# Start-up of the block: constants, first RMS norm of x, column vectors and the first weight splits, re-divided among Pool, ACT, DVE and PE with finer semaphores

A Trainium2 kernel in raw Bass, reviewed for correctness before it was run.

## The reference

~~~python
import jax, jax.numpy as jnp
from jax import lax
import numpy as np
D_MODEL = 2048
BATCH = 1
SEQ = 256
DEPTH = 1
RMS_EPS = 1e-6
ATTN_HEADS = 16
ATTN_HEAD_DIM = 128
Q_LORA = 512
KV_LORA = 256
IDX_HEADS = 16
IDX_DIM = 64
INDEX_TOPK = 256
Q_BLOCK = 128
SSM_EXPAND = 2
SSM_INNER = SSM_EXPAND * D_MODEL
SSM_HEAD_DIM = 64
SSM_HEADS = SSM_INNER // SSM_HEAD_DIM
SSM_GROUPS = 8
SSM_HEADS_PER_GROUP = SSM_HEADS // SSM_GROUPS
SSM_STATE = 128
SSM_CONV = 4
SSM_CONV_DIM = SSM_INNER + 2 * SSM_GROUPS * SSM_STATE
SSM_CHUNK = 256
PEER_HEADS = 8
PEER_NKEYS = 128
PEER_EXPERTS = PEER_NKEYS * PEER_NKEYS
PEER_KEY_DIM = 128
PEER_TOPK = 16
PEER_BLOCK = 128
IN_WIDTHS = (Q_LORA, KV_LORA, IDX_DIM, IDX_HEADS, SSM_INNER, SSM_CONV_DIM, SSM_HEADS, D_MODEL, D_MODEL)
IN_WIDTH = sum(IN_WIDTHS)
IN_OFFSETS = tuple(int(o) for o in np.cumsum(IN_WIDTHS)[:-1])
kernel_name = "hybrid_dsa_mamba2_peer_block"
def rms_norm(x, g):
    xf = x.astype(jnp.float32)
    y = xf * lax.rsqrt(jnp.mean(xf * xf, axis=-1, keepdims=True) + RMS_EPS)
    return (y * g.astype(jnp.float32)).astype(x.dtype)
def to_blocks(a, blk):
    b, s = a.shape[:2]
    return a.reshape(b, s // blk, blk, *a.shape[2:]).swapaxes(0, 1)
def from_blocks(a):
    nb, b, blk = a.shape[:3]
    return a.swapaxes(0, 1).reshape(b, nb * blk, *a.shape[3:])
def sparse_attention(q, k, v, q_idx, k_idx, w_idx):
    b, s = q.shape[:2]
    k_top = min(INDEX_TOPK, s // 4)
    n_blk = s // Q_BLOCK
    s_pos = jnp.arange(s)
    scale = ATTN_HEAD_DIM ** -0.5
    idx_scale = IDX_DIM ** -0.5
    def block(args):
        t0, qb, qib, wib = args
        t_pos = t0 + jnp.arange(Q_BLOCK)
        logits = jnp.einsum('bqhd,bsd->bqhs', qib, k_idx)
        score = jnp.einsum('bqhs,bqh->bqs', jax.nn.relu(logits), wib).astype(jnp.float32) * idx_scale
        causal = s_pos[None, :] <= t_pos[:, None]
        score = jnp.where(causal[None], score, -jnp.inf)
        _, sel = lax.top_k(score, k_top)
        kg = jax.vmap(lambda kk, ii: kk[ii])(k, sel)
        vg = jax.vmap(lambda vv, ii: vv[ii])(v, sel)
        att = jnp.einsum('bqhd,bqkhd->bqhk', qb, kg).astype(jnp.float32) * scale
        valid = sel <= t_pos[None, :, None]
        att = jnp.where(valid[:, :, None, :], att, -jnp.inf)
        p = jax.nn.softmax(att, axis=-1).astype(vg.dtype)
        return jnp.einsum('bqhk,bqkhd->bqhd', p, vg)
    t0s = jnp.arange(n_blk) * Q_BLOCK
    out = lax.map(block, (t0s, to_blocks(q, Q_BLOCK), to_blocks(q_idx, Q_BLOCK), to_blocks(w_idx, Q_BLOCK)))
    return from_blocks(out)
def ssd_scan(xs, dt, a_neg, bm, cm):
    b, s = xs.shape[:2]
    pad = (-s) % SSM_CHUNK
    n_c = (s + pad) // SSM_CHUNK
    def chunks(a):
        a = jnp.pad(a, [(0, 0), (0, pad)] + [(0, 0)] * (a.ndim - 2))
        return a.reshape(b, n_c, SSM_CHUNK, *a.shape[2:]).swapaxes(0, 1)
    causal = jnp.tril(jnp.ones((SSM_CHUNK, SSM_CHUNK), bool))
    def step(state, inp):
        xc, dtc, bc, cc = inp
        cum = jnp.cumsum(dtc * a_neg, axis=1)
        diff = cum[:, :, None, :] - cum[:, None, :, :]
        decay = jnp.exp(jnp.where(causal[None, :, :, None], diff, -jnp.inf))
        cb = jnp.repeat(jnp.einsum('btgn,bsgn->btsg', cc, bc), SSM_HEADS_PER_GROUP, axis=-1)
        y_intra = jnp.einsum('btsh,bshp->bthp', cb * decay * dtc[:, None, :, :], xc)
        ch = jnp.repeat(cc, SSM_HEADS_PER_GROUP, axis=2)
        bh = jnp.repeat(bc, SSM_HEADS_PER_GROUP, axis=2)
        y_inter = jnp.einsum('bthn,bhpn->bthp', ch, state) * jnp.exp(cum)[..., None]
        w_end = jnp.exp(cum[:, -1:, :] - cum) * dtc
        new_state = state * jnp.exp(cum[:, -1, :])[:, :, None, None] + jnp.einsum('bsh,bshn,bshp->bhpn', w_end, bh, xc)
        return new_state, y_intra + y_inter
    state0 = jnp.zeros((b, SSM_HEADS, SSM_HEAD_DIM, SSM_STATE), jnp.float32)
    _, y = lax.scan(step, state0, (chunks(xs), chunks(dt), chunks(bm), chunks(cm)))
    return y.swapaxes(0, 1).reshape(b, n_c * SSM_CHUNK, SSM_HEADS, SSM_HEAD_DIM)[:, :s]
def mamba2_mixer(z, xbc, dt_raw, conv_w, conv_b, dt_bias, a_log, d_skip, g_ssm):
    b, s = z.shape[:2]
    xbc = lax.conv_general_dilated(xbc, conv_w[:, None, :], window_strides=(1,), padding=[(SSM_CONV - 1, 0)],
                                   dimension_numbers=('NWC', 'WIO', 'NWC'), feature_group_count=SSM_CONV_DIM) + conv_b
    xbc = jax.nn.silu(xbc)
    xs, bm, cm = jnp.split(xbc, [SSM_INNER, SSM_INNER + SSM_GROUPS * SSM_STATE], axis=-1)
    xs = xs.reshape(b, s, SSM_HEADS, SSM_HEAD_DIM).astype(jnp.float32)
    bm = bm.reshape(b, s, SSM_GROUPS, SSM_STATE).astype(jnp.float32)
    cm = cm.reshape(b, s, SSM_GROUPS, SSM_STATE).astype(jnp.float32)
    dt = jax.nn.softplus(dt_raw.astype(jnp.float32) + dt_bias.astype(jnp.float32))
    a_neg = -jnp.exp(a_log.astype(jnp.float32))
    y = ssd_scan(xs, dt, a_neg, bm, cm)
    y = y + d_skip.astype(jnp.float32)[:, None] * xs
    y = y.reshape(b, s, SSM_INNER) * jax.nn.silu(z.astype(jnp.float32))
    yg = y.reshape(b, s, SSM_GROUPS, SSM_INNER // SSM_GROUPS)
    yg = yg * lax.rsqrt(jnp.mean(yg * yg, axis=-1, keepdims=True) + RMS_EPS)
    y = yg.reshape(b, s, SSM_INNER) * g_ssm.astype(jnp.float32)
    return y.astype(z.dtype)
def peer_ffn(h, w_peer_q, peer_keys, peer_u, peer_v):
    b, s, _ = h.shape
    q = (h @ w_peer_q).reshape(b, s, PEER_HEADS, 2, PEER_KEY_DIM)
    sc = jnp.einsum('bshcd,hckd->bshck', q, peer_keys).astype(jnp.float32)
    s1, i1 = lax.top_k(sc[..., 0, :], PEER_TOPK)
    s2, i2 = lax.top_k(sc[..., 1, :], PEER_TOPK)
    cand_s = (s1[..., :, None] + s2[..., None, :]).reshape(b, s, PEER_HEADS, PEER_TOPK * PEER_TOPK)
    cand_i = (i1[..., :, None] * PEER_NKEYS + i2[..., None, :]).reshape(b, s, PEER_HEADS, PEER_TOPK * PEER_TOPK)
    top_s, pos = lax.top_k(cand_s, PEER_TOPK)
    eid = jnp.take_along_axis(cand_i, pos, axis=-1)
    gate = jax.nn.softmax(top_s, axis=-1).astype(h.dtype)
    def block(args):
        hb, eb, gb = args
        u = peer_u[eb]
        act = jax.nn.gelu(jnp.einsum('bthkd,btd->bthk', u, hb), approximate=False)
        vv = peer_v[eb]
        return jnp.einsum('bthk,bthkd->btd', gb * act, vv)
    out = lax.map(block, (to_blocks(h, PEER_BLOCK), to_blocks(eid, PEER_BLOCK), to_blocks(gate, PEER_BLOCK)))
    return from_blocks(out)
def hybrid_layer(x, g_norm1, w_in, g_cq, g_ckv, w_uq, w_ukv, g_qn, g_kn, w_iq, w_o_attn,
                 conv_w, conv_b, dt_bias, a_log, d_skip, g_ssm, w_o_ssm, w_out,
                 g_norm2, w_peer_q, peer_keys, peer_u, peer_v):
    b, s, _ = x.shape
    h = rms_norm(x, g_norm1)
    proj = h @ w_in
    c_q, c_kv, k_idx, w_idx, z, xbc, dt_raw, gate_a, gate_b = jnp.split(proj, IN_OFFSETS, axis=-1)
    cq = rms_norm(c_q, g_cq)
    ckv = rms_norm(c_kv, g_ckv)
    q = rms_norm((cq @ w_uq).reshape(b, s, ATTN_HEADS, ATTN_HEAD_DIM), g_qn)
    kv = (ckv @ w_ukv).reshape(b, s, ATTN_HEADS, 2 * ATTN_HEAD_DIM)
    k = rms_norm(kv[..., :ATTN_HEAD_DIM], g_kn)
    v = kv[..., ATTN_HEAD_DIM:]
    q_idx = (cq @ w_iq).reshape(b, s, IDX_HEADS, IDX_DIM)
    attn = sparse_attention(q, k, v, q_idx, k_idx, w_idx * IDX_HEADS ** -0.5)
    y_a = attn.reshape(b, s, ATTN_HEADS * ATTN_HEAD_DIM) @ w_o_attn
    y_b = mamba2_mixer(z, xbc, dt_raw, conv_w, conv_b, dt_bias, a_log, d_skip, g_ssm) @ w_o_ssm
    mixed = jax.nn.sigmoid(gate_a) * y_a + jax.nn.sigmoid(gate_b) * y_b
    x = x + mixed @ w_out
    x = x + peer_ffn(rms_norm(x, g_norm2), w_peer_q, peer_keys, peer_u, peer_v)
    return x
def setup_inputs(seed: int = 0) -> dict:
    key = jax.random.key(seed)
    ks = jax.random.split(key, 26)
    L = DEPTH
    f32 = jnp.float32
    def nrm(k, shape, fan_in):
        return jax.random.normal(k, shape, f32) * (fan_in ** -0.5)
    def gain(k, n):
        return 1.0 + 0.02 * jax.random.normal(k, (L, n), f32)
    dt0 = jnp.exp(jax.random.uniform(ks[13], (L, SSM_HEADS), f32, minval=float(np.log(1e-3)), maxval=float(np.log(1e-1))))
    return {
        "x": jax.random.normal(ks[0], (BATCH, SEQ, D_MODEL), f32),
        "g_norm1": gain(ks[1], D_MODEL),
        "w_in": nrm(ks[2], (L, D_MODEL, IN_WIDTH), D_MODEL),
        "g_cq": gain(ks[3], Q_LORA),
        "g_ckv": gain(ks[4], KV_LORA),
        "w_uq": nrm(ks[5], (L, Q_LORA, ATTN_HEADS * ATTN_HEAD_DIM), Q_LORA),
        "w_ukv": nrm(ks[6], (L, KV_LORA, ATTN_HEADS * 2 * ATTN_HEAD_DIM), KV_LORA),
        "g_qn": gain(ks[7], ATTN_HEAD_DIM),
        "g_kn": gain(ks[8], ATTN_HEAD_DIM),
        "w_iq": nrm(ks[9], (L, Q_LORA, IDX_HEADS * IDX_DIM), Q_LORA),
        "w_o_attn": nrm(ks[10], (L, ATTN_HEADS * ATTN_HEAD_DIM, D_MODEL), ATTN_HEADS * ATTN_HEAD_DIM),
        "conv_w": nrm(ks[11], (L, SSM_CONV, SSM_CONV_DIM), SSM_CONV),
        "conv_b": 0.02 * jax.random.normal(ks[12], (L, SSM_CONV_DIM), f32),
        "dt_bias": dt0 + jnp.log(-jnp.expm1(-dt0)),
        "a_log": jnp.log(jax.random.uniform(ks[14], (L, SSM_HEADS), f32, minval=1.0, maxval=16.0)),
        "d_skip": 1.0 + 0.1 * jax.random.normal(ks[15], (L, SSM_HEADS), f32),
        "g_ssm": gain(ks[16], SSM_INNER),
        "w_o_ssm": nrm(ks[17], (L, SSM_INNER, D_MODEL), SSM_INNER),
        "w_out": nrm(ks[18], (L, D_MODEL, D_MODEL), D_MODEL),
        "g_norm2": gain(ks[19], D_MODEL),
        "w_peer_q": nrm(ks[20], (L, D_MODEL, PEER_HEADS * 2 * PEER_KEY_DIM), D_MODEL),
        "peer_keys": nrm(ks[21], (L, PEER_HEADS, 2, PEER_NKEYS, PEER_KEY_DIM), PEER_KEY_DIM),
        "peer_u": nrm(ks[22], (L, PEER_EXPERTS, D_MODEL), D_MODEL),
        "peer_v": nrm(ks[23], (L, PEER_EXPERTS, D_MODEL), PEER_HEADS),
    }
def reference(x, g_norm1, w_in, g_cq, g_ckv, w_uq, w_ukv, g_qn, g_kn, w_iq, w_o_attn,
              conv_w, conv_b, dt_bias, a_log, d_skip, g_ssm, w_o_ssm, w_out,
              g_norm2, w_peer_q, peer_keys, peer_u, peer_v):
    for layer in range(DEPTH):
        x = hybrid_layer(x, g_norm1[layer], w_in[layer], g_cq[layer], g_ckv[layer], w_uq[layer], w_ukv[layer],
                         g_qn[layer], g_kn[layer], w_iq[layer], w_o_attn[layer],
                         conv_w[layer], conv_b[layer], dt_bias[layer], a_log[layer], d_skip[layer], g_ssm[layer],
                         w_o_ssm[layer], w_out[layer], g_norm2[layer], w_peer_q[layer], peer_keys[layer],
                         peer_u[layer], peer_v[layer])
    return x
_drawn_inputs = setup_inputs
def setup_inputs(seed=0):
    import zlib
    import numpy as np
    out = dict(_drawn_inputs(seed))
    spreads = {}
    factors = {'g_cq': 3.142,
     'g_ckv': 5.605,
     'g_qn': 6.281,
     'g_kn': 7.519,
     'g_ssm': 16.726,
     'conv_b': 3.958,
     'g_norm2': 7.468}
    for name, (base, spread) in spreads.items():
        noise = np.random.default_rng([zlib.crc32(name.encode()), seed]).standard_normal(out[name].shape)
        drawn = base * np.exp(spread * noise) if base else spread * noise
        out[name] = __import__('jax').numpy.asarray(drawn.astype(out[name].dtype))
    for name, factor in factors.items():
        out[name] = (out[name] * factor).astype(out[name].dtype)
    return out
~~~

## The kernel before

This version passed the check below.

Parts that the change does not touch are left out, as marked.

~~~python
from contextlib import ExitStack
import concourse.bass as bass
from concourse import mybir
ALU = mybir.AluOpType
ACT = mybir.ActivationFunctionType
AX = mybir.AxisListType
F32 = mybir.dt.float32
F32R = mybir.dt.float32r
I32 = mybir.dt.int32
BF16 = mybir.dt.bfloat16
U32 = mybir.dt.uint32
P = 128
BANK = 512
PIECE_KC = 2
RING = 4
AHEAD = RING - 1
U_RING = 4
V_SLOTS = 7
V_RING = V_SLOTS + 1
GROUP = 32
DOT_SCALE = 2.0 ** -12
DENSE = 32
SIDE = 1
EARLY_HEADS = 2
EARLY_KEYS = 16
DENSE_HEAD = 16
DENSE_TAIL = 8
TURN = 4
HOT = 8
HOT_RING = 4
CHUNK = 16
LANES = P // DENSE
NEG = -1.0e30
FAR = 3.0e38
TAKEN = -3.4e38
EPS = 1e-6
RSQRT_MAGIC = float(0x5F3759DF)
# ... lines 38 to 56 left out
def hybrid_block(nc, x, g_norm1, w_in, g_cq, g_ckv, w_uq, w_ukv, g_qn, g_kn, w_iq, w_o_attn,
                 conv_w, conv_b, dt_bias, a_log, d_skip, g_ssm, w_o_ssm, w_out,
                 g_norm2, w_peer_q, peer_keys, peer_u, peer_v, out):
    T, D = x.shape[1], x.shape[2]
    NT = T // P
    KC = D // P
    QL, KVL = g_cq.shape[1], g_ckv.shape[1]
    HD = g_qn.shape[1]
    HEADS = w_uq.shape[2] // HD
    IDXH = 16
    IDXD = w_iq.shape[2] // IDXH
    TOPK = T // 4
    SH = dt_bias.shape[1]
    INNER = g_ssm.shape[1]
    SG = 8
    GH = SH // SG
    SHD = INNER // SH
    CONVD = conv_w.shape[2]
    CC = CONVD // P
    XC = INNER // P
    TAPS = conv_w.shape[1]
    PH = peer_keys.shape[1]
    NK = peer_keys.shape[3]
    PK = 16
# ... lines 81 to 90 left out
    KP = KC // PIECE_KC
# ... lines 92 to 95 left out
    J = 4
    J_P = 2 + 2 + KP
    n_ya = n_attn + (J - 1) * J_P + 4
    n_ssm = n_ya + 4 * KP
    YA_EARLY = 2 * (J - 1)
    YA_ORDER = [(b, k) for ks in (range(YA_EARLY), range(YA_EARLY, KP)) for b in range(2) for k in ks]
    YA_ORDER += [(b, k) for b in (2, 3) for k in range(KP)]
    G_P = 4 * KP
# ... lines 104 to 129 left out
    COLS = 5 * CC + KC + XC + (QL + KVL) // P + 2 + KC
# ... lines 131 to 217 left out
    cum_dram = nc.dram_tensor("cum_dram", (SG, GH * T), F32, kind="Internal").ap()
    UNITS = NT * PH
# ... lines 220 to 260 left out
    EXPERTS = NK * NK
    PICKS = PH * PK
    x1_dram = nc.dram_tensor("x1_dram", (T, D), F32, kind="Internal").ap()
# ... lines 264 to 340 left out
    with ExitStack() as ctx:
        def sem(name):
            return ctx.enter_context(nc.semaphore(name))
        acc = [ctx.enter_context(nc.psum_tensor(f"acc{i}", [P, 2, BANK], F32)) for i in "AB"]
        A, B = acc
        small = ctx.enter_context(nc.psum_tensor("small", [P, 2, BANK], F32))
        pair_d = ctx.enter_context(nc.psum_tensor("pair_d", [P, 2, BANK], F32))
        raw_landed = [sem(f"raw_landed{i}") for i in range(RING)]
        hi_split = sem("hi_split")
        lo_split = sem("lo_split")
        w_used = sem("w_used")
        acc_free_act = sem("acc_free_act")
        acc_free_dve = sem("acc_free_dve")
        small_full = sem("small_full")
        small_free_act = sem("small_free_act")
        small_free_dve = sem("small_free_dve")
        turned_hi = sem("turned_hi")
        rows_landed = sem("rows_landed")
        x_landed = [sem(f"x_landed{t}") for t in range(NT)]
        steps_landed = sem("steps_landed")
        consts = sem("consts")
        pool_step = sem("pool_step")
        dve_step = sem("dve_step")
        dve_passed = sem("dve_passed")
        pool_passed = sem("pool_passed")
        x_squared = sem("x_squared")
        x_rstd = sem("x_rstd")
        xn_ready = sem("xn_ready")
        squared = sem("squared")
        sp_in = sem("sp_in")
        sp_exp = sem("sp_exp")
        qi_split = sem("qi_split")
        da_ready = sem("da_ready")
        da_hi = sem("da_hi")
        da_lo = sem("da_lo")
        relu_used = sem("relu_used")
        conv_g_ready = sem("conv_g_ready")
        conv_biased = sem("conv_biased")
        conv_done = sem("conv_done")
        conv_act = sem("conv_act")
        sq_used = sem("sq_used")
        qn_ready = sem("qn_ready")
        masked = sem("masked")
# ... lines 384 to 455 left out
        J_AD = 3
        J_U, J_ACT, J_DVE = 12, 4, 8
        sf_act_j, sf_dve_j = IDXH, U_first + 4 + 1
        U_ssm = U_attn + J * J_U
        G_U, G_ACT, G_DVE = 4, 2, 2
        sf_act_g, sf_dve_g = sf_act_j + J * J_ACT, sf_dve_j + J * J_DVE
        U_late = U_ssm + SG * G_U
        sf_act_l, sf_dve_l = sf_act_g + SG * G_ACT, sf_dve_g + SG * G_DVE
        T_j = 8 + 3
        T_g = T_j + J * 2
        T_l = T_g + SG * 2
        af_dve_j, af_act_j = 4, 2
        af_dve_y, af_act_y = af_dve_j + J * J_AD - 1, af_act_j + 3 * J
        af_dve_g, af_act_g = af_dve_y, af_act_y + 4
        af_dve_l, af_act_l = af_dve_g + 5 * SG, af_act_g + 2 * SG
        N_CONSTS = 3
        CQ_AT = (4, 5)
        BC0_AT = (4, 9, 14)
        POOL_SPLITS = KP + 3
        FIRST_TOP = KP
        TOP_TICKS = 6
        X1_AT = (4, 5)
        SCORES_AT = 0
        FAVOR_AT = 3
        LEAD = PK + 3
        def top_units(u):
            return range(2 * u, 2 * u + 2) if u < 8 else range(0)
        def last_top(u):
            return top_units(u) and top_units(u)[-1] == UNITS - 1
        V_IN_U = PK * (UNITS - 1)
        U_EARLY, U_LATE = U_RING, U_RING + 1
        U_EARLY_FROM, U_EARLY_TO, U_LATE_FROM = PK, 100, 131
        U_EARLY_BLOCK = DENSE_HEAD + DENSE_TAIL
# ... lines 489 to 500 left out
        U_EARLY_LAST = max(i for i in range(U_EARLY_TO) if u_place[i] == U_EARLY)
# ... lines 502 to 506 left out
        FIRST_V_AT = (PK - 3, PK - 1)
        V_PAIRS = V_IN_U - 4
# ... lines 509 to 514 left out
        V_EARLY, V_LATE = V_RING, V_RING + 1
        V_LATE_FROM = 120
# ... lines 517 to 535 left out
        U_TURNS = D // (TURN * P)
        CHUNKS = T // CHUNK
        HOTS = CHUNK // HOT
        U_AT, PICKS_AT, CHUNKS_AT, DENSE_V_AT = 1, 27, 28, 36
        MERGE_DOT, GATE_DOT, WEIGH_DOT = 149, 132, 137
        CHUNKS_EACH = 2
# ... lines 542 to 587 left out
        def _(sp):
# ... lines 589 to 600 left out
            def gate_block(n, local, g):
                for j in range(KP):
                    slot = (local + j) % RING
                    sp.wait_ge(lo_split, n + j - RING + 1)
                    half = BANK // 2
                    for b in range(2):
# ... lines 607 to 676 left out
            sp.wait_ge(merged, 4)
            sp.dma_start(out[0, 0:P, :], x1_back[:, :]).then_inc(stored, 16)
            for c in range(4):
                cols = slice(c * BANK, (c + 1) * BANK)
                sp.wait_ge(merged, 4 + c + 1)
                sp.dma_start(out[0, P:2 * P, cols], dense_raw[:, 0, cols]).then_inc(stored, 16)
            sp.wait_ge(stored, 16 * 5)
        @block.gpsimd
        def _(pool):
            steps = Steps(pool, pool_step)
            def select(t, pattern, base, channel, fill):
                steps.wait()
                return pool.affine_select(out=t, in_=t, pattern=pattern, compare_op=ALU.is_ge, fill=fill,
                                          base=base, channel_multiplier=channel)
            steps.mark(pool.memset(ident[:, :], 0.0))
            steps.mark(pool.memset(tri[:, :], 1.0))
            steps.mark(pool.memset(ones[:, :], 1.0))
            steps.mark(pool.memset(causal[:, :, :], FAR))
            steps.mark(pool.memset(keep_c[:, :], 0.0))
            steps.mark(pool.memset(past[:, :], FAR))
            steps.mark(pool.iota(iota_i[:, :], pattern=[[1, PK]], base=0, channel_multiplier=0))
            steps.wait()
            steps.mark(pool.affine_select(out=ident[:, :], in_=ident[:, :], compare_op=ALU.not_equal, fill=1.0,
                                          base=0, pattern=[[-1, P]], channel_multiplier=1))
            steps.mark(select(tri[:, :], [[1, P]], 0, -1, 0.0))
            for t in range(NT):
                steps.mark(select(causal[:, t, :], [[-1, T]], t * P, 1, -FAR))
            steps.mark(select(keep_c[:, 0:P], [[-1, P]], 0, 1, NEG))
            steps.mark(select(keep_c[:, P:3 * P], [[-1, T]], P, 1, NEG))
            for b in (0, 2):
                steps.mark(select(past[:, b * P:(b + 1) * P], [[1, P]], 0, -1, NEG))
            steps.mark(pool.tensor_copy(iota16[:, :], iota_i[:, :]))
            steps.wait()
            for i, t in enumerate((tri, ones, ones)):
                pool.tensor_copy(cum_rhs0[:, i, :], t[:, :]).then_inc(consts, 1)
            taps = columns[:, 0:(TAPS + 1) * CC].rearrange("p (k c) -> p k c", c=CC)
            pool.wait_ge(small_free_dve, 1)
            pool.tensor_copy(conv_g[:, :, :], taps[:, :, XC:XC + 4]).then_inc(conv_g_ready, 1)
            pool.wait_ge(lo_split, n_bc0)
            for n in range(n_bc0, n_bc0 + POOL_SPLITS):
                slot = n % RING
                pool.wait_ge(hi_split, n + 1)
                pool.tensor_tensor(w_lo[:, slot, :, :], w_raw[:, slot, :, :], w_hi[:, slot, :, :].bitcast(F32),
                                   ALU.subtract).then_inc(lo_split, 1)
            with pool.Fori(0, J - 1) as j:
                pool.wait_ge(acc_free_dve, j * J_AD + af_dve_j)
                pool.tensor_copy(conv_g[:, :, :], taps[:, :, bass.ds(j * 4 + (XC + 4), 4)]).then_inc(conv_g_ready, 1)
            pool.wait_ge(steps_landed, 48)
            pool.wait_ge(da_lo, 1)
            pool.wait_ge(small_free_dve, sf_dve_j)
            steps.mark(pool.tensor_copy(per_head[:, 4, :], steps_bc[:, 2, :]))
            steps.wait()
            pool.wait_ge(conv_act, 4)
            pool.wait_ge(acc_free_act, af_act_g)
# ... lines 731 to 733 left out
            with pool.Fori(0, SG) as g:
                pool.wait_ge(small_free_dve, g * G_DVE + sf_dve_g)
                pool.dma_start(cum_row[:, :, :].rearrange("p h t -> p (h t)"),
                               cum_dram[bass.ds(g, 1), :].broadcast_to([P, GH * T])).then_inc(cum_landed, 16)
                pool.tensor_copy(conv_g[:, :, :], taps[:, :, bass.ds(g * 4, 4)]).then_inc(group_ready, 1)
                pool.tensor_copy(bc_g[:, :, :], bc_pairs[:, :, bass.ds(g, 1), :].rearrange("p k g t -> p k (g t)")).then_inc(group_ready, 1)
                pool.tensor_copy(per_head_g[:, :, :], per_head[:, :, bass.ds(g * GH, GH)]).then_inc(group_ready, 1)
                pool.tensor_copy(gain_g[:, :], columns[:, bass.ds(g * 4 + (5 * CC + KC), 4)]).then_inc(group_ready, 1)
                pool.wait_ge(group_ready, g * 4 + 4)
                pool.wait_ge(small_free_act, g * G_ACT + (sf_act_g + G_ACT))
# ... lines 744 to 752 left out
            for d in range(4):
                cols = slice(d * BANK, (d + 1) * BANK)
                pool.wait_ge(acc_free_dve, af_dve_l - 4 + d + 1)
                steps.mark(pool.tensor_tensor(yb[:, :, cols], yb[:, :, cols], gate_b[:, :, cols], ALU.mult))
                steps.wait()
                pool.tensor_tensor(ya[:, :, cols], ya[:, :, cols], yb[:, :, cols], ALU.add).then_inc(mixed, 1)
            pool.wait_ge(small_free_dve, sf_dve_l)
            pool.wait_ge(acc_free_dve, af_dve_l)
            for t in range(NT):
# ... lines 762 to 764 left out
            def gather_u(u, k):
                n = PK * u + k
                if n == U_EARLY_FROM:
                    pool.wait_ge(h2_ready, NT)
                    pool.wait_ge(small_full, U_late + 20 + 4 * NT)
                elif n == U_LATE_FROM:
                    pool.wait_ge(u_free, PK * PH)
# ... lines 772 to 778 left out
            def gather_v(n):
                u, m = n // PK, n % PK
                if n < 2:
                    pool.wait_ge(lo_split, n_all - 2 * (1 - n))
                elif n < 6:
                    pool.wait_ge(w_used, n_all - 2 * (1 - n % 2))
                elif n < V_RING:
                    pool.wait_ge(h2_ready, NT)
                    pool.wait_ge(small_full, U_late + 20 + 4 * NT)
                if V_IN_U <= n < V_IN_U + U_RING:
                    pool.wait_ge(u_free, u_earlier[n - V_IN_U + PK * UNITS] + 1)
# ... lines 790 to 800 left out
            steps.mark(pool.iota(iota_ki[:, :], pattern=[[1, NK]], base=0, channel_multiplier=0))
            steps.wait()
            pool.sem_inc(pool_passed, 1)
            pool.tensor_copy(iota_k[:, :], iota_ki[:, :]).then_inc(iota_ready, 1)
# ... lines 805 to 831 left out
        def _(act):
            def split(at):
                slot = at.k % RING
                act.wait_ge(raw_landed[slot], at.landed())
                if at.per or at.k >= RING:
                    act.wait_ge(w_used, at.count(1 - RING))
                w = width_of(at)
                act.activation(w_hi[:, slot, :, 0:w], w_raw[:, slot, :, 0:w], ACT.Copy).then_inc(hi_split, 1)
            def tick(at):
                if at.per or at.k + AHEAD < n_all:
                    split(at.plus(AHEAD))
            def full(u):
                act.wait_ge(small_full, u + 1)
            def turn_hi(u, bank, dst, gain, first):
                full(u)
                for i in range(2):
                    ins = act.activation(dst[:, first + i, :], small[:, bank, i * T:(i + 1) * T], ACT.Copy,
                                         scale=1.0 if gain is None else gain[:, first + i:first + i + 1])
                ins.then_inc(turned_hi, 1)
            def vec(i, row, v):
                n = v.shape[0]
                act.dma_start(rows[row:row + n, i, :], v).then_inc(rows_landed, 16)
            def by_rows(v):
                return v.rearrange("a (c p) -> (a c) p", p=P)
            taps = conv_w[0].rearrange("k (c p) -> (k c) p", p=P)
            vec(0, 0, taps[0:2 * CC, :])
            vec(1, 0, taps[2 * CC:4 * CC, :])
            row = 0
            for v in (conv_b, g_norm1, g_ssm, g_cq, g_ckv, g_qn, g_kn, g_norm2):
                vec(2, row, by_rows(v))
                row += v.shape[1] // P
            act.wait_ge(consts, N_CONSTS)
            act.activation(ss[:, 15:16], ones[:, 0:1], ACT.Square)
            act.wait_ge(x_landed[1], 16)
            act.activation(x_junk2[:, :], x_sb[:, 1, :], ACT.Square, accum_out=ss[:, 1:2]).then_inc(x_squared, 1)
            act.wait_ge(x_rstd, 1)
            act.activation(x_sb[:, 1, :], x_sb[:, 1, :], ACT.Copy, scale=rstd[:, 1:2]).then_inc(xn_ready, 1)
            def x1_turn(r):
                if r % 2 == 0:
                    d = r // 2
                    act.wait_ge(acc_free_dve, af_dve_l + d + 1)
                    for t in range(NT):
                        act.activation(sq2[:, t, :], x1[:, t, d * BANK:(d + 1) * BANK], ACT.Square,
                                       accum_out=ss[:, 8 + 4 * t + d:9 + 4 * t + d]).then_inc(x1_squared, 1)
                turn_hi(U_late + 12 + r, r % 2, q_act_hi, g2, 2 * r)
            g2 = columns[:, COLS - KC:COLS]
            g1 = columns[:, 5 * CC:5 * CC + KC]
            c_cqg = 5 * CC + KC + XC
            act.wait_ge(small_free_dve, 1)
            for r in range(2):
                turn_hi(U_turn_x + r, (U_turn_x + r) % 2, act_hi, g1, 2 * r)
            for n in range(AHEAD):
                split(At(n))
            for n in range(2 * KP + 4):
                tick(At(n))
                if n + 2 < KP:
                    turn_hi(U_turn_x + n + 2, (U_turn_x + n) % 2, act_hi, g1, 2 * (n + 2))
                if n == KP - 1:
                    done(act, At(n))
                    for t in range(NT):
                        act.activation(sq_flat[:, t * BANK:t * BANK + QL], A[:, t, 0:QL], ACT.Square,
                                       accum_out=ss[:, t:t + 1]).then_inc(squared, 1)
                if n - KP in CQ_AT:
                    r = CQ_AT.index(n - KP)
                    turn_hi(U_first + r, (U_first + r) % 2, cqt_hi, columns[:, c_cqg:c_cqg + 4], 2 * r)
                if n == 2 * KP - 1:
                    done(act, At(n))
                    act.wait_ge(acc_free_dve, 1)
                    for t in range(NT):
                        act.activation(sq_flat[:, t * BANK:t * BANK + KVL], B[:, t, 0:KVL], ACT.Square,
                                       accum_out=ss[:, t:t + 1]).then_inc(squared, 1)
                if n == n_idx:
                    act.wait_ge(sp_in, 1)
# ... lines 905 to 907 left out
                if n in (n_idx + 1, n_idx + 3):
                    b = (n - n_idx) // 2
                    done(act, At(n))
                    act.activation(qi_hi[:, 4 * b:4 * b + 4, :].rearrange("p c t -> p (c t)"),
                                   (A, pair_d)[b][:, :, :].rearrange("p b n -> p (b n)"),
                                   ACT.Copy).then_inc(acc_free_act, 1)
                if n == n_idx + 2:
                    turn_hi(U_first + 2, U_first % 2, ckvt_hi, columns[:, c_cqg + 4:c_cqg + 6], 0)
            for h in range(IDXH):
# ... lines 917 to 921 left out
                if h == 13:
                    act.wait_ge(da_ready, 1)
                    act.activation(da_split[:, 0:2, :], sp[:, 6, :].rearrange("p (t h) -> p t h", t=NT),
                                   ACT.Copy).then_inc(da_hi, 1)
                if h in BC0_AT:
                    tick(At(n_bc0 + BC0_AT.index(h)))
            def bias_bc(first, ready):
                act.wait_ge(conv_g_ready, ready)
                for c in range(4):
                    o = bc_t[:, c, :] if isinstance(first, int) else bc_t[:, bass.ds(first + c, 1), :].rearrange("p c t -> p (c t)")
                    act.activation(o, chan(pair_d, c), ACT.Identity, bias=conv_g[:, TAPS, c:c + 1],
                                   scale=conv_g[:, TAPS - 1, c:c + 1]).then_inc(conv_biased, 1)
            for k in range(len(BC0_AT), KP):
                tick(At(n_bc0 + k))
# ... lines 936 to 940 left out
            def trip(j, last=False):
# ... lines 942 to 946 left out
                queries = q_raw[:, :, :, :].rearrange("p t h d -> p (t h d)")
                act.activation(queries, B[:, :, :].rearrange("p t n -> p (t n)"), ACT.Copy).then_inc(acc_free_act, 1)
                act.wait_ge(acc_free_dve, j * J_AD + (af_dve_j - 1))
                act.wait_ge(acc_free_act, j * 3 + (af_act_j + 1))
                act.activation(sq_flat[:, :], queries, ACT.Square).then_inc(squared, 1)
                for k in range(2):
                    tick(at(2 + k))
                    done(act, at(2 + k))
                    ps = (A if k == 0 else B)[:, :, :].rearrange("p t (h n) -> p t h n", h=2)
                    for t in range(NT):
                        if k == 0 and t == 0:
                            act.wait_ge(sq_used, j * 2 + 1)
                        act.activation(sq[:, 4 * t + 2 * k:4 * t + 2 * k + 2, :], ps[:, t, :, 0:HD],
                                       ACT.Square).then_inc(squared, 1)
                    act.activation(kv_raw[:, :, 2 * k:2 * k + 2, :].rearrange("p t h d -> p t (h d)"),
                                   (A if k == 0 else B)[:, :, :], ACT.Copy).then_inc(acc_free_act, 1)
                for k, (dst, gain) in enumerate(((q_t, q_gain), (q_t, q_gain), (k_t, k_gain), (k_t, k_gain))):
                    if k % 2 == 0:
# ... lines 965 to 967 left out
                    act.activation(dst[:, 2 * (k % 2):2 * (k % 2) + 2, :].rearrange("p h t -> p (h t)"),
                                   small[:, k % 2, :], ACT.Copy, scale=gain).then_inc(small_free_act, 1)
                for h in range(4):
                    if h % 2 == 0:
                        tick(at(8 + h // 2))
                    act.wait_ge(masked, j * 4 + (h + 1))
                    for t, (a, b) in enumerate(((0, P), (P, 3 * P))):
                        act.activation(prob[:, h, a:b], prob[:, h, a:b], ACT.Exp, bias=row_max[:, h, t:t + 1],
                                       accum_out=row_sum[:, h, t:t + 1]).then_inc(exped, 1)
                tick(at(10))
                tick(at(11))
# ... lines 979 to 1175 left out
            def copy_gates(c):
                act.wait_ge(hot_used, HOTS * (c + 1))
                if c >= 2:
                    act.wait_ge(gates_turned, c - 1)
                act.activation(u_t[:, c % 2, :], gate_bank(c), ACT.Copy).then_inc(gates_copied, 1)
            def hots(period):
                first = (period - CHUNKS_AT) * CHUNKS_EACH
# ... lines 1183 to 1209 left out
        def _(dve):
            steps = Steps(dve, dve_step)
            def split(at):
                slot = at.k % RING
                dve.wait_ge(hi_split, at.count(1))
                w = width_of(at)
                dve.tensor_tensor(w_lo[:, slot, :, 0:w], w_raw[:, slot, :, 0:w], w_hi[:, slot, :, 0:w].bitcast(F32),
                                  ALU.subtract).then_inc(lo_split, 1)
            def tick(at):
                if at.per or at.k + AHEAD < n_all:
                    split(at.plus(AHEAD))
            def step(instruction):
                steps.mark(instruction)
                steps.wait()
            def rsqrt(n, width):
                v, y, a, i = rq_v[:, 0:n], rstd[:, 0:n], rq_a[:, 0:n], rq_i[:, 0:n]
# ... lines 1226 to 1232 left out
            RSQRT_STEPS = 3 + 3 * 3
            def conv_taps(acc_sb, ps, biased, first=None):
                dve.wait_ge(conv_biased, biased)
                for back in range(1, TAPS):
# ... lines 1237 to 1242 left out
                                                       conv_g[:, TAPS - 1 - back, c:c + 1], o, ALU.mult, ALU.add)
                        if back < TAPS - 1:
                            steps.mark(ins)
                    if back < TAPS - 1:
                        steps.wait()
                ins.then_inc(acc_free_dve, 1)
            CONV_STEPS = 4 * (TAPS - 2)
            def turn_lo(count, bank, hi, lo, gain, first):
                dve.wait_ge(turned_hi, count)
                for i in range(2):
                    ins = dve.scalar_tensor_tensor(
                        lo[:, first + i, :], small[:, bank, i * T:(i + 1) * T],
                        1.0 if gain is None else gain[:, first + i:first + i + 1],
                        hi[:, first + i, :].bitcast(F32), ALU.mult, ALU.subtract)
                ins.then_inc(small_free_dve, 1)
            dve.wait_ge(x_landed[0], 16)
            step(dve.tensor_tensor_reduce(x_junk[:, :], x_sb[:, 0, :], x_sb[:, 0, :], 1.0, 0.0, ALU.mult,
                                          ALU.add, ss[:, 0:1]))
            dve.wait_ge(x_squared, 1)
            rsqrt(NT, D)
            dve.sem_inc(x_rstd, 1)
            dve.tensor_scalar(x_sb[:, 0, :], x_sb[:, 0, :], rstd[:, 0:1], None, ALU.mult).then_inc(xn_ready, 1)
            dve.wait_ge(small_full, 1)
            dve.tensor_copy(columns[:, :], small[:, 0, 0:COLS]).then_inc(small_free_dve, 1)
            dve.wait_ge(small_free_dve, 1)
            g1 = columns[:, 5 * CC:5 * CC + KC]
            c_cqg = 5 * CC + KC + XC
            for r in range(2):
                turn_lo(r + 1, (U_turn_x + r) % 2, act_hi, act_lo, g1, 2 * r)
            for n in range(AHEAD):
                split(At(n))
            for n in range(2 * KP + 1):
                tick(At(n))
                if n + 2 < KP:
                    turn_lo(n + 2 + 1, (U_turn_x + n) % 2, act_hi, act_lo, g1, 2 * (n + 2))
                if n == KP - 1:
                    dve.wait_ge(squared, NT)
                    rsqrt(NT, QL)
                    for t in range(NT):
                        ins = dve.tensor_scalar(cqn[:, t, :], A[:, t, 0:QL], rstd[:, t:t + 1], None, ALU.mult)
                    ins.then_inc(acc_free_dve, 1)
                if n - KP in CQ_AT:
                    r = CQ_AT.index(n - KP)
                    turn_lo(8 + r + 1, (U_first + r) % 2, cqt_hi, cqt_lo, columns[:, c_cqg:c_cqg + 4], 2 * r)
                if n == 2 * KP - 1:
# ... lines 1288 to 1298 left out
                    for t in range(NT):
                        steps.mark(dve.tensor_tensor(sp[:, 0, t * SH:(t + 1) * SH], B[:, t, IN2 - SH:IN2], steps_bc[:, 0, :], ALU.add))
                    steps.wait()
                    dve.tensor_scalar(sp[:, 1, :], sp[:, 0, :], -1.0, None, ALU.mult).then_inc(acc_free_dve, 1)
                    dve.wait_ge(acc_free_dve, 3)
                    dve.tensor_tensor(sp[:, 1, :], sp[:, 1, :], sp[:, 0, :], ALU.min).then_inc(sp_in, 1)
            for b in range(2):
                dve.wait_ge(acc_free_act, b + 1)
                blocks = slice(4 * b, 4 * b + 4)
                dve.tensor_tensor(qi_lo[:, blocks, :].rearrange("p c t -> p (c t)"),
                                  (A, pair_d)[b][:, :, :].rearrange("p b n -> p (b n)"),
                                  qi_hi[:, blocks, :].bitcast(F32).rearrange("p c t -> p (c t)"),
                                  ALU.subtract).then_inc(qi_split, 1)
                if b == 0:
                    dve.wait_ge(small_full, U_first + 4)
                    step(dve.tensor_copy(ki_hi[:, :], small[:, (U_first + 3) % 2, 0:T]))
                    dve.tensor_tensor(ki_lo[:, :], small[:, (U_first + 3) % 2, 0:T], ki_hi[:, :].bitcast(F32),
                                      ALU.subtract).then_inc(small_free_dve, 1)
                    turn_lo(11, U_first % 2, ckvt_hi, ckvt_lo, columns[:, c_cqg + 4:c_cqg + 6], 0)
            def softplus(h):
# ... lines 1319 to 1354 left out
            dve.tensor_tensor(da_split[:, 2:4, :], sp[:, 6, :].rearrange("p (t h) -> p t h", t=NT),
                              da_split[:, 0:2, :].bitcast(F32), ALU.subtract).then_inc(da_lo, 1)
            dve.wait_ge(relu_used, IDXH)
            dve.wait_ge(consts, N_CONSTS)
            step(dve.tensor_tensor(score[:, :, :], score[:, :, :], causal[:, :, :], ALU.min))
            for t in range(NT):
# ... lines 1361 to 1364 left out
                if t == 0:
                    dve.wait_ge(small_full, U_cum + 1)
                    dve.tensor_scalar(per_head[:, 0:2, :].rearrange("p t h -> p (t h)"), small[:, U_cum % 2, 0:NT * SH],
                                      -1.0, None, ALU.mult).then_inc(small_free_dve, 1)
# ... lines 1369 to 1799 left out
        def _(pe):
            def piece(at, width, acc_out, hi, lo, kc, first, last, channels):
                slot = at.k % RING
                pe.wait_ge(lo_split, at.count(1))
                for i in range(PIECE_KC):
                    start, stop = first and i == 0, last and i == PIECE_KC - 1
# ... lines 1806 to 1820 left out
                            pe.matmul(o, ah, wl, start=False, stop=False)
                            ins = pe.matmul(o, al, wh, start=False, stop=stop)
                ins.then_inc(w_used, 1)
            def pieces(at, which, width, acc_out, channels=False):
                for k in which:
                    piece(at.plus(k), width, acc_out, act_hi, act_lo, PIECE_KC * k, k == 0, k == KP - 1, channels)
            def transpose_to(out, in_, n=P):
                return pe.transpose(out, in_, ident[0:n, 0:n])
            def turn(bank, src, first):
                for i in range(2):
                    for t in range(NT):
                        ins = transpose_to(small[:, bank, i * T + t * P:i * T + (t + 1) * P],
                                           src[:, t, (first + i) * P:(first + i + 1) * P])
                ins.then_inc(small_full, 1)
            pe.wait_ge(rows_landed, 10 * 16)
            pe.wait_ge(consts, N_CONSTS)
            transpose_to(small[:, 0, 0:2 * CC], rows[0:2 * CC, 0, :], 2 * CC)
            transpose_to(small[:, 0, 2 * CC:4 * CC], rows[0:2 * CC, 1, :], 2 * CC)
            n_vec = COLS - 4 * CC
            transpose_to(small[:, 0, 4 * CC:COLS], rows[0:n_vec, 2, :], n_vec).then_inc(small_full, 1)
            pe.wait_ge(xn_ready, NT)
            def turn_x(r):
                if r >= 1:
                    pe.wait_ge(small_free_dve, r)
                turn((U_turn_x + r) % 2, x_sb, 2 * r)
            turn_x(0)
            turn_x(1)
            for k in range(KP):
                pe.wait_ge(small_free_dve, U_turn_x + k + 1)
                pieces(At(0), range(k, k + 1), QL, A)
                if k + 2 < KP:
                    turn_x(k + 2)
            for k in range(KP):
                pieces(At(KP), range(k, k + 1), IN2, B)
                if k in CQ_AT:
                    if k == CQ_AT[0]:
                        pe.wait_ge(acc_free_dve, 1)
                    r = CQ_AT.index(k)
                    turn((U_first + r) % 2, cqn, 2 * r)
            pe.wait_ge(small_free_dve, S0_dve + 2)
            for b, o in ((0, A), (1, pair_d)):
                for k in range(2):
                    if b == 1 and k == 1:
                        pe.wait_ge(acc_free_dve, 3)
                        turn((U_first + 2) % 2, ckvn, 0)
                        for t in range(NT):
                            ins = transpose_to(small[:, (U_first + 3) % 2, t * P:(t + 1) * P],
                                               kidx2[:, t].rearrange("p a d -> p (a d)"))
                        ins.then_inc(small_full, 1)
                    piece(At(n_idx + 2 * b + k), BANK, o, cqt_hi, cqt_lo, 2 * k, k == 0, k == 1, True)
            pe.wait_ge(small_free_dve, S0_dve + 4)
            def bc0(k):
                pieces(At(n_bc0), range(k, k + 1), BANK, pair_d, True)
            for h in range(IDXH):
                half = slice(IDXD * (h % 2), IDXD * (h % 2) + IDXD)
                if h % (IDXH // 2) == 0:
                    pe.wait_ge(qi_split, h // (IDXH // 2) + 1)
                if h >= 2:
                    pe.wait_ge(small_free_act, h - 1)
                for t in range(NT):
                    o = small[:, (U_idx + h) % 2, t * T:(t + 1) * T]
                    q_hi = qi_hi[half, h // 2, t * P:(t + 1) * P]
                    pe.matmul(o, q_hi, ki_hi[half, :], start=True, stop=False)
                    pe.matmul(o, q_hi, ki_lo[half, :], start=False, stop=False)
                    ins = pe.matmul(o, qi_lo[half, h // 2, t * P:(t + 1) * P], ki_hi[half, :], start=False, stop=True)
                ins.then_inc(small_full, 1)
                if h in BC0_AT:
                    bc0(BC0_AT.index(h))
            bc0(len(BC0_AT))
            pe.wait_ge(small_free_act, IDXH)
            pe.wait_ge(da_lo, 1)
            cum = small[:, U_cum % 2, 0:NT * SH].rearrange("p (t h) -> p t h", t=NT)
            pe.matmul(cum[:, 0, :], cum_rhs0[:, 0, :], da_split[:, 0, :], start=True, stop=False)
            pe.matmul(cum[:, 0, :], cum_rhs0[:, 0, :], da_split[:, 2, :], start=False, stop=True)
            pe.matmul(cum[:, 1, :], cum_rhs0[:, 1, :], da_split[:, 0, :], start=True, stop=False)
            pe.matmul(cum[:, 1, :], cum_rhs0[:, 1, :], da_split[:, 2, :], start=False, stop=False)
            pe.matmul(cum[:, 1, :], cum_rhs0[:, 0, :], da_split[:, 1, :], start=False, stop=False)
            pe.matmul(cum[:, 1, :], cum_rhs0[:, 0, :], da_split[:, 3, :], start=False, stop=True).then_inc(small_full, 1)
            for k in range(len(BC0_AT) + 1, KP):
                bc0(k)
            def trip(j, last=False):
                def at(k):
                    return At(n_attn + (J - 1) * J_P + k) if last else At(n_attn + k, j, J_P)
                def act_free(n):
                    pe.wait_ge(small_free_act, j * J_ACT + (sf_act_j + n))
                def dve_free(n):
                    pe.wait_ge(small_free_dve, j * J_DVE + (sf_dve_j + n))
                def bc(first, n=1):
                    if not last:
# ... lines 1910 to 1913 left out
                def turn_pair(src, k):
                    for i in range(2):
                        for t in range(NT):
                            ins = transpose_to(small[:, k % 2, i * T + t * P:i * T + (t + 1) * P],
                                               src[:, t, 2 * (k % 2) + i, 0:HD])
                    ins.then_inc(small_full, 1)
                def scores(h):
                    o = small[:, h % 2, :]
                    pe.matmul(o[:, 0:P], q_t[:, h, 0:P], k_t[:, h, 0:P], start=True, stop=True)
                    pe.matmul(o[:, P:3 * P], q_t[:, h, P:2 * P], k_t[:, h, :], start=True, stop=True).then_inc(small_full, 1)
                def turn_probs(h):
                    pe.wait_ge(probs, j * 4 + (h + 1))
                    dve_free(3 + h)
                    for b in range(3):
                        ins = transpose_to(small[:, h % 2, b * P:(b + 1) * P], prob[:, h, b * P:(b + 1) * P])
                    ins.then_inc(small_full, 1)
                def weigh(r):
                    for i in range(2):
# ... lines 1932 to 2241 left out
_INS = ["x", "g_norm1", "w_in", "g_cq", "g_ckv", "w_uq", "w_ukv", "g_qn", "g_kn", "w_iq", "w_o_attn",
        "conv_w", "conv_b", "dt_bias", "a_log", "d_skip", "g_ssm", "w_o_ssm", "w_out",
        "g_norm2", "w_peer_q", "peer_keys", "peer_u", "peer_v"]
_OUTS = [((1, 256, 2048), "float32")]
def kernel(**inputs):
# ... lines 2247 to 2252 left out
    for name in _INS:
        a = _np.ascontiguousarray(inputs[name])
        arrays[f"in_{name}_dram"] = a
        args.append(nc.dram_tensor(f"in_{name}_dram", a.shape, _mybir.dt.from_np(a.dtype), kind="ExternalInput").ap())
    for i, (shape, dtype) in enumerate(_OUTS):
        dt = _mybir.dt.from_np(_np.dtype(dtype))
        args.append(nc.dram_tensor(f"out_{i}_dram", shape, dt, kind="ExternalOutput").ap())
# ... lines 2260 to 2264 left out
~~~

## The change

The change shortens the time before the first projection matmul. Pool builds `ident` and `ones` first and announces them with `ident_ready`, so PE and ACT no longer wait for every constant. ACT and DVE each square one half of both row tiles, then scale x in four column chunks, and PE turns a chunk as soon as `x0_ready` and `x1_ready` report it. ACT splits the first two weight pieces while the norm is being finished, and Pool takes over the low parts of those two.

~~~diff
--- before.py
+++ after.py
@@ -357,16 +357,18 @@
         turned_hi = sem("turned_hi")
         rows_landed = sem("rows_landed")
         x_landed = [sem(f"x_landed{t}") for t in range(NT)]
         steps_landed = sem("steps_landed")
+        ident_ready = sem("ident_ready")
         consts = sem("consts")
         pool_step = sem("pool_step")
         dve_step = sem("dve_step")
         dve_passed = sem("dve_passed")
         pool_passed = sem("pool_passed")
         x_squared = sem("x_squared")
+        x0_ready = sem("x0_ready")
         x_rstd = sem("x_rstd")
-        xn_ready = sem("xn_ready")
+        x1_ready = sem("x1_ready")
         squared = sem("squared")
         sp_in = sem("sp_in")
         sp_exp = sem("sp_exp")
         qi_split = sem("qi_split")
@@ -468,8 +470,10 @@
         af_dve_y, af_act_y = af_dve_j + J * J_AD - 1, af_act_j + 3 * J
         af_dve_g, af_act_g = af_dve_y, af_act_y + 4
         af_dve_l, af_act_l = af_dve_g + 5 * SG, af_act_g + 2 * SG
         N_CONSTS = 3
+        POOL_FIRST = 2
+        HALF = D // 2
         CQ_AT = (4, 5)
         BC0_AT = (4, 9, 14)
         POOL_SPLITS = KP + 3
         FIRST_TOP = KP
@@ -688,24 +692,28 @@
                 steps.wait()
                 return pool.affine_select(out=t, in_=t, pattern=pattern, compare_op=ALU.is_ge, fill=fill,
                                           base=base, channel_multiplier=channel)
             steps.mark(pool.memset(ident[:, :], 0.0))
+            steps.mark(pool.memset(ones[:, :], 1.0))
+            steps.wait()
+            pool.affine_select(out=ident[:, :], in_=ident[:, :], compare_op=ALU.not_equal, fill=1.0,
+                               base=0, pattern=[[-1, P]], channel_multiplier=1).then_inc(ident_ready, 1)
             steps.mark(pool.memset(tri[:, :], 1.0))
-            steps.mark(pool.memset(ones[:, :], 1.0))
             steps.mark(pool.memset(causal[:, :, :], FAR))
             steps.mark(pool.memset(keep_c[:, :], 0.0))
             steps.mark(pool.memset(past[:, :], FAR))
             steps.mark(pool.iota(iota_i[:, :], pattern=[[1, PK]], base=0, channel_multiplier=0))
-            steps.wait()
-            steps.mark(pool.affine_select(out=ident[:, :], in_=ident[:, :], compare_op=ALU.not_equal, fill=1.0,
-                                          base=0, pattern=[[-1, P]], channel_multiplier=1))
             steps.mark(select(tri[:, :], [[1, P]], 0, -1, 0.0))
             for t in range(NT):
                 steps.mark(select(causal[:, t, :], [[-1, T]], t * P, 1, -FAR))
             steps.mark(select(keep_c[:, 0:P], [[-1, P]], 0, 1, NEG))
             steps.mark(select(keep_c[:, P:3 * P], [[-1, T]], P, 1, NEG))
             for b in (0, 2):
                 steps.mark(select(past[:, b * P:(b + 1) * P], [[1, P]], 0, -1, NEG))
+            for n in range(POOL_FIRST):
+                pool.wait_ge(hi_split, n + 1)
+                pool.tensor_tensor(w_lo[:, n, :, :], w_raw[:, n, :, :], w_hi[:, n, :, :].bitcast(F32),
+                                   ALU.subtract).then_inc(lo_split, 1)
             steps.mark(pool.tensor_copy(iota16[:, :], iota_i[:, :]))
             steps.wait()
             for i, t in enumerate((tri, ones, ones)):
                 pool.tensor_copy(cum_rhs0[:, i, :], t[:, :]).then_inc(consts, 1)
@@ -859,14 +867,21 @@
             row = 0
             for v in (conv_b, g_norm1, g_ssm, g_cq, g_ckv, g_qn, g_kn, g_norm2):
                 vec(2, row, by_rows(v))
                 row += v.shape[1] // P
-            act.wait_ge(consts, N_CONSTS)
+            act.wait_ge(ident_ready, 1)
             act.activation(ss[:, 15:16], ones[:, 0:1], ACT.Square)
-            act.wait_ge(x_landed[1], 16)
-            act.activation(x_junk2[:, :], x_sb[:, 1, :], ACT.Square, accum_out=ss[:, 1:2]).then_inc(x_squared, 1)
+            for t in range(NT):
+                act.wait_ge(x_landed[t], 16)
+                act.activation(x_junk2[:, t * HALF:(t + 1) * HALF], x_sb[:, t, HALF:D], ACT.Square,
+                               accum_out=ss[:, 2 + t:3 + t]).then_inc(x_squared, 1)
+            def scale_x(c):
+                cols = slice(c * BANK, (c + 1) * BANK)
+                act.activation(x_sb[:, 1, cols], x_sb[:, 1, cols], ACT.Copy, scale=rstd[:, 1:2]).then_inc(x1_ready, 1)
+            for n in range(POOL_FIRST):
+                split(At(n))
             act.wait_ge(x_rstd, 1)
-            act.activation(x_sb[:, 1, :], x_sb[:, 1, :], ACT.Copy, scale=rstd[:, 1:2]).then_inc(xn_ready, 1)
+            scale_x(0)
             def x1_turn(r):
                 if r % 2 == 0:
                     d = r // 2
                     act.wait_ge(acc_free_dve, af_dve_l + d + 1)
@@ -879,10 +894,12 @@
             c_cqg = 5 * CC + KC + XC
             act.wait_ge(small_free_dve, 1)
             for r in range(2):
                 turn_hi(U_turn_x + r, (U_turn_x + r) % 2, act_hi, g1, 2 * r)
-            for n in range(AHEAD):
+                scale_x(1 + r)
+            for n in range(POOL_FIRST, AHEAD):
                 split(At(n))
+            scale_x(3)
             for n in range(2 * KP + 4):
                 tick(At(n))
                 if n + 2 < KP:
                     turn_hi(U_turn_x + n + 2, (U_turn_x + n) % 2, act_hi, g1, 2 * (n + 2))
@@ -1254,23 +1271,31 @@
                         lo[:, first + i, :], small[:, bank, i * T:(i + 1) * T],
                         1.0 if gain is None else gain[:, first + i:first + i + 1],
                         hi[:, first + i, :].bitcast(F32), ALU.mult, ALU.subtract)
                 ins.then_inc(small_free_dve, 1)
-            dve.wait_ge(x_landed[0], 16)
-            step(dve.tensor_tensor_reduce(x_junk[:, :], x_sb[:, 0, :], x_sb[:, 0, :], 1.0, 0.0, ALU.mult,
-                                          ALU.add, ss[:, 0:1]))
-            dve.wait_ge(x_squared, 1)
+            for t in range(NT):
+                dve.wait_ge(x_landed[t], 16)
+                steps.mark(dve.tensor_tensor_reduce(x_junk[:, t * HALF:(t + 1) * HALF], x_sb[:, t, 0:HALF],
+                                                    x_sb[:, t, 0:HALF], 1.0, 0.0, ALU.mult, ALU.add,
+                                                    ss[:, t:t + 1]))
+                if t == 0:
+                    dve.wait_ge(small_full, 1)
+                    dve.tensor_copy(columns[:, :], small[:, 0, 0:COLS]).then_inc(small_free_dve, 1)
+            steps.wait()
+            dve.wait_ge(x_squared, NT)
+            step(dve.tensor_tensor(ss[:, 0:NT], ss[:, 0:NT], ss[:, NT:2 * NT], ALU.add))
             rsqrt(NT, D)
             dve.sem_inc(x_rstd, 1)
-            dve.tensor_scalar(x_sb[:, 0, :], x_sb[:, 0, :], rstd[:, 0:1], None, ALU.mult).then_inc(xn_ready, 1)
-            dve.wait_ge(small_full, 1)
-            dve.tensor_copy(columns[:, :], small[:, 0, 0:COLS]).then_inc(small_free_dve, 1)
+            for c in range(4):
+                cols = slice(c * BANK, (c + 1) * BANK)
+                dve.tensor_scalar(x_sb[:, 0, cols], x_sb[:, 0, cols], rstd[:, 0:1], None, ALU.mult).then_inc(x0_ready, 1)
             dve.wait_ge(small_free_dve, 1)
             g1 = columns[:, 5 * CC:5 * CC + KC]
             c_cqg = 5 * CC + KC + XC
             for r in range(2):
                 turn_lo(r + 1, (U_turn_x + r) % 2, act_hi, act_lo, g1, 2 * r)
-            for n in range(AHEAD):
+            dve.wait_ge(lo_split, POOL_FIRST)
+            for n in range(POOL_FIRST, AHEAD):
                 split(At(n))
             for n in range(2 * KP + 1):
                 tick(At(n))
                 if n + 2 < KP:
@@ -1832,15 +1857,16 @@
                         ins = transpose_to(small[:, bank, i * T + t * P:i * T + (t + 1) * P],
                                            src[:, t, (first + i) * P:(first + i + 1) * P])
                 ins.then_inc(small_full, 1)
             pe.wait_ge(rows_landed, 10 * 16)
-            pe.wait_ge(consts, N_CONSTS)
+            pe.wait_ge(ident_ready, 1)
             transpose_to(small[:, 0, 0:2 * CC], rows[0:2 * CC, 0, :], 2 * CC)
             transpose_to(small[:, 0, 2 * CC:4 * CC], rows[0:2 * CC, 1, :], 2 * CC)
             n_vec = COLS - 4 * CC
             transpose_to(small[:, 0, 4 * CC:COLS], rows[0:n_vec, 2, :], n_vec).then_inc(small_full, 1)
-            pe.wait_ge(xn_ready, NT)
             def turn_x(r):
+                pe.wait_ge(x0_ready, r // 2 + 1)
+                pe.wait_ge(x1_ready, r // 2 + 1)
                 if r >= 1:
                     pe.wait_ge(small_free_dve, r)
                 turn((U_turn_x + r) % 2, x_sb, 2 * r)
             turn_x(0)
@@ -1888,8 +1914,9 @@
                     bc0(BC0_AT.index(h))
             bc0(len(BC0_AT))
             pe.wait_ge(small_free_act, IDXH)
             pe.wait_ge(da_lo, 1)
+            pe.wait_ge(consts, N_CONSTS)
             cum = small[:, U_cum % 2, 0:NT * SH].rearrange("p (t h) -> p t h", t=NT)
             pe.matmul(cum[:, 0, :], cum_rhs0[:, 0, :], da_split[:, 0, :], start=True, stop=False)
             pe.matmul(cum[:, 0, :], cum_rhs0[:, 0, :], da_split[:, 2, :], start=False, stop=True)
             pe.matmul(cum[:, 1, :], cum_rhs0[:, 1, :], da_split[:, 0, :], start=True, stop=False)
~~~

## The check

The check is the build for the chip, then a run in the instruction-level simulator with its race detector on. The run must end, and the outputs must be finite and agree with the reference within bounds. The ways it can end:

A. it passes
B. a data race: two accesses to the same memory (SBUF, PSUM or DRAM) that nothing orders, a PSUM bank conflict among them
C. a semaphore race: a wait that different increments can meet, or an increment or clear that is not ordered with a wait and can change what the wait sees
D. deadlock or hang: instructions wait on each other for ever, whether the build finds the cycle, the simulator stops, or the run times out
E. NaN or inf turns up in an output or on the way
F. wrong values: finite, but they differ from the reference by more than the check allows
G. a read of memory that was never written or still holds another tile's data, or an access out of bounds
H. the build refuses the kernel: no space, an operand or instruction that the hardware rules do not allow, or a check of the builder such as low-precision accumulation
I. the chip stops the program with an error

## The review, before the run

**Weight ring (the riskiest change).** Pool now writes `w_lo` slots 0 and 1 and raises `lo_split` to 2.
- Pool waits `hi_split` 1 and 2. ACT's `split(At(0))` and `split(At(1))` come before its `x_rstd` wait, so they need only `raw_landed`.
- DVE runs `dve.wait_ge(lo_split, POOL_FIRST)` before its own piece 2. Increments therefore come in piece order 1, 2 (Pool), then 3 onward (DVE). PE's wait for piece n cannot be met by another piece.
- ACT's `hi_split` order is still 0, 1, 2.
- Piece 4 reuses slot 0. ACT waits `w_used` before overwriting `w_hi`, and DVE waits for that `hi_split`, so PE's read and Pool's write both come first.
- Pool uses full slots. The first pieces have width QL = 512 = BANK, so no unwritten columns are read.

**Deadlock.** `ident_ready` needs only Pool. `small_full` 1 needs the ten row DMAs and `ident_ready`. DVE's new early wait for `small_full` depends on neither x scaling nor Pool's later work. `x_rstd` needs DVE and `x_squared`, both reachable. Pool's `hi_split` wait stands before `consts`, and ACT no longer waits for `consts`. No cycle is found.

**Constants.** `ones` and the `ident` memset are marked and waited before the `affine_select` that raises `ident_ready`, so ACT's read of `ones` and PE's of `ident` are ordered. `cum_rhs0` is first read in the cum matmuls, and `pe.wait_ge(consts, N_CONSTS)` now stands just before them. DVE keeps its own `consts` wait before `causal`. `iota_i` is finished before `iota16` because every `select` begins with `steps.wait()`.

**Statistics.** DVE writes `ss[:, 0:2]` and ACT writes `ss[:, 2:4]`. DVE waits its own steps and `x_squared` ≥ 2 (two ACT increments), then adds the pairs in a `step`. `rsqrt(NT, D)` still finds full sums of 2048 squares in columns 0 and 1. Junk outputs use disjoint halves within the old extents.

**In-place scaling.** DVE overwrites all of `x_sb[:, 0]`, whose upper half ACT read; `x_squared` orders that. ACT overwrites all of `x_sb[:, 1]`, whose lower half DVE read; `steps.wait()` before `x_rstd` orders that.

**Chunk counts.** `turn_x(r)` reads columns 256r to 256r+255, inside chunk r // 2, and waits for r // 2 + 1 on both semaphores. ACT supplies chunk 0 before `turn_hi` 0, chunks 1 and 2 after `turn_hi` 0 and 1, and chunk 3 before the main loop. Turn 2 needs chunk 1 and turn 6 needs chunk 3, so neither ACT nor PE waits on work queued behind itself. Each semaphore reaches 4.

**`rstd` reuse.** DVE rewrites `rstd` at n = KP - 1 = 7. ACT's last read (chunk 3) is ordered through `x1_ready`, PE's turn 6, `turned_hi` and DVE's `turn_lo` at n = 4.

**PSUM.** `columns` is copied from bank 0 of `small`. Taking `U_turn_x` = 1, as the counts imply, turn 0 uses bank 1 and turn 1 waits `small_free_dve` ≥ 1 before bank 0. The total of `small_free_dve` is unchanged.

**Numerics.** Only the summation order of the squares changes, and which engine squares which half. A near tie in a top-k could flip, but this is unlikely.

**Least trust.** The allocations of `x_junk` and `x_junk2` are not shown. If `x_junk` shared bytes with `w_lo`, DVE's squares would now race with Pool's split; formerly both were DVE's. A hidden use of `xn_ready`, or an existing `x1_ready`, would also hurt. No visible line supports any of these.

Chances: A 0.78, B 0.09, C 0.03, D 0.03, E 0.01, F 0.03, G 0.01, H 0.02, I 0.00.

Forecast: A.

## The result

The version passed the check. It also gave the right result on a Trainium2 chip.

## Why

The build, the race detector and the comparison all passed, and the chip run agreed. No run with a part left out is shown, so every slip named below is not run.

**The counted semaphore `lo_split`.** PE's wait is `pe.wait_ge(lo_split, at.count(1))`, so the count must rise in piece order.
- Pool raises it for pieces 0 and 1, each after `pool.wait_ge(hi_split, n + 1)`.
- DVE starts at piece 2 and is held by `dve.wait_ge(lo_split, POOL_FIRST)`.

Without that line, DVE's increment for piece 2 could come before one of Pool's, and PE's wait for piece 0 or 1 could be met by the wrong increment.

**ACT and Pool at the start.** In ACT's order, after the row DMAs, `act.wait_ge(ident_ready, 1)` comes first, then the squares, then `split(At(0))` and `split(At(1))`. In Pool's order, `ident_ready` is raised first, then come the two `hi_split` waits, then the `consts` increments. No cycle arises.

Had ACT kept `act.wait_ge(consts, N_CONSTS)` in its old place, ACT would wait there for increments that Pool issues only after its `hi_split` waits. Pool would wait for splits that stand after ACT's wait. That would be a deadlock.

**DVE's earlier wait for `small_full`.** It now stands before `x_rstd`. PE raises `small_full` to 1 after `rows_landed` and `ident_ready` only, and its waits for scaled x come later, inside `turn_x`. If the old `xn_ready` kind of wait stood before the vector transposes, PE would wait for scaling that DVE had not reached.

**Chunks of x.** `turn_x(r)` reads columns 256r to 256r + 255, which lie in chunk r // 2, and waits for r // 2 + 1 on `x0_ready` and `x1_ready`. ACT issues chunk 0 before its first turn, chunks 1 and 2 after `turn_hi` of turns 0 and 1, and chunk 3 before the main loop. `turn_hi` of turn 6 is in that loop at n = 4. If `scale_x(3)` stood after the loop, ACT would wait at turn 6 for PE's turn, and PE would wait for `x1_ready` to reach 4, which ACT raises only later.

**Scaling in place.** Each row tile is now read by both engines.
- DVE overwrites tile 0 after `dve.wait_ge(x_squared, NT)`, so ACT's read of the upper half is over.
- ACT overwrites tile 1 after `x_rstd`, which DVE raises after `steps.wait()`, so DVE's read of the lower half is over.

With the old count of 1 on `x_squared`, ACT's second square and `ss[:, 3:4]` would be unordered.

**The sums.** DVE fills `ss` columns 0 and 1, ACT fills 2 and 3, and one add folds them before `rsqrt(NT, D)`. Both halves of 1024 columns are covered. Leaving out the add would give each row the mean of half its squares over the full width.

**Constants.** `ident` and `ones` are finished by `steps.wait()` and the `affine_select` that raises `ident_ready`. `cum_rhs0` depends on `consts`, and PE's wait for it moved to just before the matmuls that read it. Dropping it altogether would have left those reads with no wait on the increments of the copies that fill `cum_rhs0`.

**What is not settled.** The allocations of `x_junk` and `x_junk2`, SP's loader for the first pieces and the users of `keep_c` and `past` are not in the printed code. The pass shows that they did not break this run. It does not say which lines order them. No timing is shown, so whether the start became shorter is open.

## On a chip

Program order alone does not order the eight Pool cores against each other on the chip: the Trainium skill's GPSIMD Engine Reference says consecutive Pool instructions are no barrier between cores. Here `steps.wait()` stands between the memset of `ident` and the `affine_select`, and the new Pool splits read data behind `hi_split`; this rests on the code. The chip run gave the right result, which covers that run's timing and no other.

## The review in hindsight

The forecast was right. The step that decided it was the weight ring: "Increments therefore come in piece order 1, 2 (Pool), then 3 onward (DVE)", drawn from `dve.wait_ge(lo_split, POOL_FIRST)`. The deadlock paragraph found the other decisive fact, that Pool's `hi_split` wait precedes `consts` while ACT no longer waits for `consts`.

Two places were thinner than they could have been. For `rstd`, the review followed a long chain through PE and the turns; `dve.wait_ge(squared, NT)` stands directly before that `rsqrt`, and ACT raises `squared` there after all its `scale_x` calls. It followed the reuse of `w_hi` and `w_lo` but said nothing of SP reloading `w_raw`, although Pool had become its last reader for two slots; the printed `gate_block` shows SP waiting on `lo_split`, which keeps its meaning.

The bank of turn 0 was taken from counts. There was stronger support: in the passing earlier version DVE copied `columns` after its last `xn_ready` increment, and PE's first turn did not wait for that copy. In the new version PE's first turn waits for `x0_ready`, which DVE raises later in its order than the copy.

## What to carry to other kernels

When part of a counted stream of work moves to another engine, check that the increments of the shared semaphore still come in item order, with a wait where the stream passes from one engine to the next. When an early wait is replaced by a narrower one, list what the old wait covered and find the line that now covers each reader. When two engines each read half of a buffer that is later overwritten in place, the overwriter must wait for the other engine's read as well as its own.
